# RMS-norm reciprocal square roots moved from VectorE iterations to a GpSimd power, with the scale factors folded into the sums of squares

A Trainium2 kernel in Tile, reviewed for correctness before it was run.

## The reference

~~~python
import math
import jax, jax.numpy as jnp
from jax import lax
import numpy as np
D_MODEL = 1024
BATCH = 1
SEQ = 256
DEPTH = 1
CHUNK = 64
Q_BLOCK = 128
HG_HEADS = 8
HG_DK = 128
HG_DV = D_MODEL // HG_HEADS
HG_KW = HG_HEADS * HG_DK
HG_VW = HG_HEADS * HG_DV
FOX_HEADS = 8
FOX_DH = 128
FOX_W = FOX_HEADS * FOX_DH
MEM_LEN = 256
MEM_HEADS = 4
MEM_DH = D_MODEL // MEM_HEADS
D_FF = 2816
N_BRANCH = 2
EPS = 1e-6
IN_SPLITS = [HG_KW, HG_KW, HG_VW, HG_VW, FOX_W, FOX_W, FOX_W, FOX_HEADS, N_BRANCH * D_MODEL]
IN_COLS = sum(IN_SPLITS)
IN_OFFSETS = list(np.cumsum(IN_SPLITS)[:-1])
kernel_name = "hgrn2_fox_macaron_sandwich_hybrid"
def rmsnorm(x, g):
    x32 = x.astype(jnp.float32)
    y = x32 * lax.rsqrt(jnp.mean(x32 * x32, axis=-1, keepdims=True) + EPS)
    return (y * g.astype(jnp.float32)).astype(x.dtype)
def swiglu(h, w_in, w_down):
    gate, up = jnp.split(h @ w_in, 2, axis=-1)
    return (jax.nn.silu(gate) * up) @ w_down
def hgrn2_chunkwise(q, f_logit, inp, lb):
    B, S = q.shape[0], q.shape[1]
    n = S // CHUNK
    f = lb + (1.0 - lb) * jax.nn.sigmoid(f_logit.astype(jnp.float32))
    logf = jnp.log(f)
    k = 1.0 - f
    q = jax.nn.silu(q.astype(jnp.float32))
    inp = inp.astype(jnp.float32)
    def to_chunks(t):
        return t.reshape(B, n, CHUNK, t.shape[2], t.shape[3]).transpose(1, 0, 3, 2, 4)
    qc, kc, ic = to_chunks(q), to_chunks(k), to_chunks(inp)
    bc = jnp.cumsum(to_chunks(logf), axis=3)
    mask = jnp.tril(jnp.ones((CHUNK, CHUNK), dtype=bool))[:, :, None]
    def step(state, xs):
        qt, kt, it, bt = xs
        diff = bt[:, :, :, None, :] - bt[:, :, None, :, :]
        decay = jnp.exp(jnp.where(mask, diff, -jnp.inf))
        a = jnp.einsum('bhtd,bhsd,bhtsd->bhts', qt, kt, decay)
        o_intra = jnp.einsum('bhts,bhsv->bhtv', a, it)
        o_inter = jnp.einsum('bhtd,bhdv->bhtv', qt * jnp.exp(bt), state)
        b_last = bt[:, :, -1:, :]
        new_state = jnp.exp(b_last[:, :, 0, :])[..., None] * state + jnp.einsum(
            'bhsd,bhsv->bhdv', kt * jnp.exp(b_last - bt), it)
        return new_state, o_intra + o_inter
    s0 = jnp.zeros((B, q.shape[2], HG_DK, HG_DV), jnp.float32)
    _, o = lax.scan(step, s0, (qc, kc, ic, bc))
    return o.transpose(1, 0, 3, 2, 4).reshape(B, S, HG_VW)
def fox_attention(q, k, v, f_logit):
    B, S, H, dh = q.shape
    n_blk = S // Q_BLOCK
    scale = 1.0 / math.sqrt(dh)
    c = jnp.cumsum(jax.nn.log_sigmoid(f_logit.astype(jnp.float32)), axis=1).transpose(0, 2, 1)
    k32 = k.astype(jnp.float32)
    v32 = v.astype(jnp.float32)
    qb = q.astype(jnp.float32).reshape(B, n_blk, Q_BLOCK, H, dh).transpose(1, 0, 3, 2, 4)
    cb = c.reshape(B, H, n_blk, Q_BLOCK).transpose(2, 0, 1, 3)
    kpos = jnp.arange(S)
    def block(args):
        qi, ci, blk = args
        s = jnp.einsum('bhqd,bkhd->bhqk', qi, k32) * scale
        s = s + ci[..., None] - c[:, :, None, :]
        qpos = blk * Q_BLOCK + jnp.arange(Q_BLOCK)
        s = jnp.where(kpos[None, :] <= qpos[:, None], s, -jnp.inf)
        p = jax.nn.softmax(s, axis=-1)
        return jnp.einsum('bhqk,bkhd->bqhd', p, v32)
    o = lax.map(block, (qb, cb, jnp.arange(n_blk)))
    return o.transpose(1, 0, 2, 3, 4).reshape(B, S, H * dh)
def mem_cross_attention(h, mem_n, w_mq, w_mkv, w_mo):
    B, S, _ = h.shape
    q = (h @ w_mq).reshape(B, S, MEM_HEADS, MEM_DH).astype(jnp.float32)
    k, v = jnp.split(mem_n @ w_mkv, 2, axis=-1)
    k = k.reshape(B, MEM_LEN, MEM_HEADS, MEM_DH).astype(jnp.float32)
    v = v.reshape(B, MEM_LEN, MEM_HEADS, MEM_DH).astype(jnp.float32)
    s = jnp.einsum('bqhd,bkhd->bhqk', q, k) * (1.0 / math.sqrt(MEM_DH))
    p = jax.nn.softmax(s, axis=-1)
    o = jnp.einsum('bhqk,bkhd->bqhd', p, v).reshape(B, S, D_MODEL).astype(h.dtype)
    return o @ w_mo
def setup_inputs(seed: int = 0) -> dict:
    key = jax.random.key(seed)
    ks = iter(jax.random.split(key, 40))
    f32 = jnp.float32
    def w(shape, fan_in):
        return jax.random.normal(next(ks), shape, f32) * (fan_in ** -0.5)
    def gain(shape):
        return 1.0 + 0.05 * jax.random.normal(next(ks), shape, f32)
    L, D = DEPTH, D_MODEL
    return {
        "x": jax.random.normal(next(ks), (BATCH, SEQ, D), f32),
        "mem": jax.random.normal(next(ks), (BATCH, MEM_LEN, D), f32),
        "ffn1_pre_g": gain((L, D)),
        "ffn1_w_in": w((L, D, 2 * D_FF), D),
        "ffn1_w_down": w((L, D_FF, D), D_FF),
        "ffn1_post_g": gain((L, D)),
        "mix_pre_g": gain((L, D)),
        "w_in": w((L, D, IN_COLS), D),
        "hg_lb_logits": 0.5 * jax.random.normal(next(ks), (L + 1, HG_HEADS, HG_DK), f32),
        "hg_norm_g": gain((L, HG_VW)),
        "fox_f_bias": 1.0 + 0.5 * jax.random.normal(next(ks), (L, FOX_HEADS), f32),
        "w_branch_a": w((L, HG_VW, D), HG_VW),
        "w_branch_b": w((L, FOX_W, D), FOX_W),
        "b_gate": 0.02 * jax.random.normal(next(ks), (L, N_BRANCH * D), f32),
        "w_out": w((L, D, D), D),
        "mix_post_g": gain((L, D)),
        "mem_pre_g": gain((L, D)),
        "mem_kv_g": gain((L, D)),
        "w_mq": w((L, D, D), D),
        "w_mkv": w((L, D, 2 * D), D),
        "w_mo": w((L, D, D), D),
        "mem_post_g": gain((L, D)),
        "ffn2_pre_g": gain((L, D)),
        "ffn2_w_in": w((L, D, 2 * D_FF), D),
        "ffn2_w_down": w((L, D_FF, D), D_FF),
        "ffn2_post_g": gain((L, D)),
    }
def reference(x, mem, ffn1_pre_g, ffn1_w_in, ffn1_w_down, ffn1_post_g,
              mix_pre_g, w_in, hg_lb_logits, hg_norm_g, fox_f_bias,
              w_branch_a, w_branch_b, b_gate, w_out, mix_post_g,
              mem_pre_g, mem_kv_g, w_mq, w_mkv, w_mo, mem_post_g,
              ffn2_pre_g, ffn2_w_in, ffn2_w_down, ffn2_post_g):
    B, S, D = x.shape
    lb_all = jnp.cumsum(jax.nn.softmax(hg_lb_logits.astype(jnp.float32), axis=0), axis=0)
    for l in range(DEPTH):
        h = rmsnorm(x, ffn1_pre_g[l])
        x = x + 0.5 * rmsnorm(swiglu(h, ffn1_w_in[l], ffn1_w_down[l]), ffn1_post_g[l])
        h = rmsnorm(x, mix_pre_g[l])
        q_a, f_a, i_a, g_a, q_b, k_b, v_b, f_b, gates = jnp.split(h @ w_in[l], IN_OFFSETS, axis=-1)
        o_a = hgrn2_chunkwise(q_a.reshape(B, S, HG_HEADS, HG_DK),
                              f_a.reshape(B, S, HG_HEADS, HG_DK),
                              i_a.reshape(B, S, HG_HEADS, HG_DV), lb_all[l])
        o_a = rmsnorm(o_a.astype(x.dtype), hg_norm_g[l]) * jax.nn.silu(g_a)
        y_a = o_a @ w_branch_a[l]
        o_b = fox_attention(q_b.reshape(B, S, FOX_HEADS, FOX_DH),
                            k_b.reshape(B, S, FOX_HEADS, FOX_DH),
                            v_b.reshape(B, S, FOX_HEADS, FOX_DH),
                            f_b + fox_f_bias[l])
        y_b = o_b.astype(x.dtype) @ w_branch_b[l]
        gate = jax.nn.sigmoid((gates + b_gate[l]).astype(jnp.float32)).reshape(B, S, N_BRANCH, D)
        y = (gate[:, :, 0] * y_a.astype(jnp.float32) + gate[:, :, 1] * y_b.astype(jnp.float32)).astype(x.dtype)
        x = x + rmsnorm(y @ w_out[l], mix_post_g[l])
        h = rmsnorm(x, mem_pre_g[l])
        mem_n = rmsnorm(mem, mem_kv_g[l])
        x = x + rmsnorm(mem_cross_attention(h, mem_n, w_mq[l], w_mkv[l], w_mo[l]), mem_post_g[l])
        h = rmsnorm(x, ffn2_pre_g[l])
        x = x + 0.5 * rmsnorm(swiglu(h, ffn2_w_in[l], ffn2_w_down[l]), ffn2_post_g[l])
    return x
_drawn_inputs = setup_inputs
def setup_inputs(seed=0):
    import zlib
    import numpy as np
    out = dict(_drawn_inputs(seed))
    spreads = {}
    factors = {'b_gate': 8.0, 'ffn2_pre_g': 2.951, 'ffn2_post_g': 4.199}
    for name, (base, spread) in spreads.items():
        noise = np.random.default_rng([zlib.crc32(name.encode()), seed]).standard_normal(out[name].shape)
        drawn = base * np.exp(spread * noise) if base else spread * noise
        out[name] = __import__('jax').numpy.asarray(drawn.astype(out[name].dtype))
    for name, factor in factors.items():
        out[name] = (out[name] * factor).astype(out[name].dtype)
    return out
~~~

## The kernel before

This version passed the check below.

Parts that the change does not touch are left out, as marked.

~~~python
import math
from contextlib import ExitStack, contextmanager
import concourse.bass as bass
import concourse.tile as tile
from concourse import mybir
from concourse.masks import make_identity
from concourse._compat import with_exitstack
F32 = mybir.dt.float32
F32R = mybir.dt.float32r
I32 = mybir.dt.int32
AF = mybir.ActivationFunctionType
ALU = mybir.AluOpType
AX = mybir.AxisListType
P = 128
D = 1024
T = 256
KB = D // P
D_FF = 2816
FC = 256
GF = 344
NFF = D_FF // FC
EPS = 1e-6
SC_RSTD = 0.375
BIG = 1e30
LEVELS = (0, 1, 2, 4, 8, 16, 32)
STAG = 3
L_ACT = 21
L_F1 = 24
L_IA = 36
L_WO = 28
L_MK = 108
L_MO = 21
L_F2 = 44
L_OA = 20
F_T = (8, 26)
F_O = (27, 42)
L_Y = 16
M_O = (24, 36)
R_AT = (18, 52, 86, 120, 160, 206, 252, 298, 344)
WARM = 8
X_AT = 11
_ORDER = [
    ("f1_in", 4 * NFF), ("f1_dn", 2 * NFF),
    ("q_a", 8), ("f_a", 8), ("i_a", 8), ("q_b", 8), ("k_b", 8), ("v_b", 8),
    ("gates", 16), ("br_a", 8), ("br_b", 8), ("w_out", 8),
    ("mk", 8), ("mv", 8), ("mq", 8), ("mo", 8),
    ("f2_in", 4 * NFF), ("f2_dn", 2 * NFF),
]
_AT = {}
_n = 0
for _name, _cnt in _ORDER:
    _AT[_name] = _n
    _n += _cnt
N_UNITS = _n
@with_exitstack
def block_kernel(ctx: ExitStack, tc: tile.TileContext, wts, head_in, gf_in, x_in, mem_in, memT_in, cols, rows, fbias, masks, out):
    nc = tc.nc
    V, S, G, PE = nc.vector, nc.scalar, nc.gpsimd, nc.tensor
    cp = ctx.enter_context(tc.tile_pool(name="consts", bufs=1))
    wp = ctx.enter_context(tc.tile_pool(name="weights", bufs=4))
    mp = ctx.enter_context(tc.tile_pool(name="data", bufs=21))
    sp = ctx.enter_context(tc.tile_pool(name="small", bufs=8))
    dp = ctx.enter_context(tc.tile_pool(name="dram", bufs=1, space=bass.MemoryType.DRAM))
    pp = ctx.enter_context(tc.tile_pool(name="psum", bufs=2, space=bass.MemoryType.PSUM))
    log = []
    def MM(*args, **kw):
        log.append(PE.matmul(*args, **kw).ins)
    @contextmanager
    def after(i):
        with tc.high_priority(), tc.issue_after(log[min(i, len(log) - 1)]):
            yield
    count = [0]
# ... lines 73 to 75 left out
    def m4(shape, dt=F32, n="m"):
        return mp.tile(shape, dt, tag="m4", name=nm(n))
    def s1(n=1, dt=F32, name="s"):
        return sp.tile([P, n], dt, tag=f"s{n}", name=nm(name), bufs=16)
    def acc():
        return pp.tile([P, 512], F32, tag="acc", name=nm("acc"), bufs=4)
    def mm():
        return pp.tile([P, 512], F32, tag="mm", name=nm("mm"), bufs=2)
    def trp():
        return pp.tile([P, 512], F32, tag="tr", name=nm("tr"), bufs=2)
    cache = {}
    loads = []
    def parts_of():
        return [wp.tile([P, D], F32R, tag=t, name=nm(t), bufs=8) for t in ("hi", "lo")]
    def load_split(src, n=512):
        raw = wp.tile([P, D], F32, tag="raw", name=nm("raw"), bufs=4)
        hi, lo = parts_of()
        r, h, l = raw, hi, lo
        if n < 512:
            r, h, l = (p.rearrange("p (k n) -> p k n", k=2)[:, :, :n] for p in (raw, hi, lo))
        loads.append(nc.sync.dma_start(r, src).ins)
        S.copy(h, r)
        V.tensor_tensor(out=l, in0=r, in1=h.bitcast(F32), op=ALU.subtract)
        return hi, lo
    def unit(name, i):
        u = _AT[name] + i
        if u not in cache:
            cache[u] = load_split(wts[u - 4])
        return cache[u]
    def chunk(name, c):
        return [unit(name, 4 * c + i) for i in range(4)]
    def blk(units, kb, n=512):
        hi, lo = units[kb // 2]
        o = (kb % 2) * 512
        return hi[:, o : o + n], lo[:, o : o + n]
    def split(hi, lo, src):
        S.copy(hi, src)
        V.tensor_tensor(out=lo, in0=src, in1=hi.bitcast(F32), op=ALU.subtract)
    class Pair:
        def __init__(self, n=2):
            self.h, self.l = [], []
            for _ in range(n):
                self.more()
        def more(self):
            self.h.append(m4([P, 4, T], F32R, "hT"))
            self.l.append(m4([P, 4, T], F32R, "lT"))
        def hi(self, kb, a=0, b=T):
            return self.h[kb // 4][:, kb % 4, a:b]
        def lo(self, kb, a=0, b=T):
            return self.l[kb // 4][:, kb % 4, a:b]
    def proj_tok(ps, X, units, h, n=512):
        a, b = h * P, h * P + P
        for kb in range(KB):
            wh, wl = blk(units, kb, n)
            MM(ps, X.hi(kb, a, b), wh, start=(kb == 0), stop=False)
            MM(ps, X.hi(kb, a, b), wl, start=False, stop=False)
            MM(ps, X.lo(kb, a, b), wh, start=False, stop=(kb == KB - 1))
    def proj_col(ps, X, units, cb):
        a, b = cb * P, cb * P + P
        for kb in range(KB):
            wh, wl = blk(units, kb)
            MM(ps, wh[:, a:b], X.hi(kb), start=(kb == 0), stop=False)
            MM(ps, wh[:, a:b], X.lo(kb), start=False, stop=False)
            MM(ps, wl[:, a:b], X.hi(kb), start=False, stop=(kb == KB - 1))
    def proj_col2(X, units, cbs):
        ps = mm()
        for j, cb in enumerate(cbs):
            proj_col(ps[:, j * T : (j + 1) * T], X, units, cb)
        return ps.rearrange("p (c t) -> p c t", c=2)
    def bc(a, shape, dim):
        return a.unsqueeze(dim).to_broadcast(shape)
    ones = cp.tile([P, P], F32, name="ones")
    V.memset(ones, 1.0)
    ident = cp.tile([P, P], F32, name="ident")
    make_identity(nc, ident)
    warm = s1(name="warm")
    xs = cp.tile([P, 2, D], F32, name="xs")
    cols_s = cp.tile([P, 64], F32, name="cols_s")
    fb_s = cp.tile([8, 1], F32, name="fb_s")
    masks_s = cp.tile([P, len(LEVELS), 64], I32, name="masks_s")
    junk = cp.tile([P, 512], F32, name="junk")
    G_F1, G_MIX, G_MEM, G_KV, G_F2, G_HG, C_LB = 0, 8, 16, 24, 32, 40, 48
    def rstd_of(s, scaled=True):
        v = s1(name="v")
        V.tensor_scalar(out=v, in0=s[:, 0:1], scalar1=s[:, 1:2], scalar2=D * EPS, op0=ALU.add, op1=ALU.add)
        y = s1(name="y")
        V.tensor_scalar(out=y.bitcast(I32), in0=v.bitcast(I32), scalar1=-0.5, scalar2=1597463007.0, op0=ALU.mult, op1=ALU.add)
        t = s1(name="t")
        V.scalar_tensor_tensor(out=t, in0=v, scalar=y, in1=y, op0=ALU.mult, op1=ALU.mult)
        z = s1(name="y")
        V.scalar_tensor_tensor(out=z, in0=t, scalar=3.0, in1=y, op0=ALU.subtract, op1=ALU.mult)
        t = s1(name="t")
        V.scalar_tensor_tensor(out=t, in0=v, scalar=z, in1=z, op0=ALU.mult, op1=ALU.mult)
        w = s1(name="t")
        V.scalar_tensor_tensor(out=w, in0=t, scalar=40.0 / 3.0, in1=t, op0=ALU.subtract, op1=ALU.mult)
        y = s1(name="y")
        V.scalar_tensor_tensor(out=y, in0=w, scalar=80.0, in1=z, op0=ALU.add, op1=ALU.mult)
        if not scaled:
            return y
        r = s1(name="rstd")
        V.tensor_scalar(out=r, in0=y, scalar1=-SC_RSTD, scalar2=None, op0=ALU.mult)
        return r
    def ssq(dst, src):
        S.activation(junk[:, : src.shape[-1]], src, AF.Square, accum_out=dst)
    def rstd_x(src):
        s = s1(2, name="ss2")
        for j in range(2):
            ssq(s[:, j : j + 1], src[j])
        return rstd_of(s)
    def x_halves(h):
        return [xs[:, h, 0:512], xs[:, h, 512:]]
    def row_of(r2):
        ps = trp()
        for h in range(2):
            dg = sp.tile([P, P], F32, tag="diag", name=nm("diag"), bufs=2)
            V.tensor_scalar(out=dg, in0=ident, scalar1=r2[h], scalar2=None, op0=ALU.mult)
            MM(ps[:, h * P : (h + 1) * P], ones, dg, start=True, stop=True)
        row = sp.tile([P, T], F32, tag="row", name=nm("row"), bufs=2)
        S.copy(row, ps[:, :T])
        return row
    def gain_split(X, kb, src, g, a=0, b=T, first=False):
        gs = cols_s[:, g + kb : g + kb + 1] if isinstance(g, int) else g
        if first:
            V.tensor_scalar(out=X.hi(kb, a, b), in0=src, scalar1=gs, scalar2=None, op0=ALU.mult)
        else:
            S.activation(X.hi(kb, a, b), src, AF.Copy, scale=gs)
        V.scalar_tensor_tensor(out=X.lo(kb, a, b), in0=src, scalar=gs, in1=X.hi(kb, a, b).bitcast(F32), op0=ALU.mult, op1=ALU.subtract)
    def to_T(X, src, h, g, qs=(0, 1)):
        for q in qs:
            ps = trp()
            for j in range(4):
                kb = 4 * q + j
                PE.transpose(ps[:, j * P : (j + 1) * P], src(kb), ident)
            for j in range(4):
                gain_split(X, 4 * q + j, ps[:, j * P : (j + 1) * P], g, h * P, h * P + P)
    def x_blocks(h):
        return lambda kb: xs[:, h, kb * P : (kb + 1) * P]
    def score_psum():
        return [p[:, a * T : (a + 1) * T] for p in (acc(), acc()) for a in range(2)]
    def load_row(i):
        r = m4([P, D], n="grow")
        nc.sync.dma_start(r, rows[i].partition_broadcast(P))
        return r
    def post(ps, h, grow, factor=1.0, store=False):
        s = s1(2, name="ss2")
        ts = []
        for j in range(2):
            ssq(s[:, j : j + 1], ps[j])
            t = sp.tile([P, 512], F32, tag="z2", name=nm("post"), bufs=3)
            V.scalar_tensor_tensor(out=t, in0=ps[j], scalar=-factor * SC_RSTD, in1=grow[:, j * 512 : (j + 1) * 512], op0=ALU.mult, op1=ALU.mult)
            ts.append(t)
        r = rstd_of(s, scaled=False)
        for j, (t, xh) in enumerate(zip(ts, x_halves(h))):
            V.scalar_tensor_tensor(out=xh, in0=t, scalar=r, in1=xh, op0=ALU.mult, op1=ALU.add)
            if store:
                nc.sync.dma_start(out[h * P : (h + 1) * P, j * 512 : (j + 1) * 512], xh)
    def post_last(ps, h, grow, factor):
        s = s1(2, name="ss2")
        ts = []
        for j in range(2):
            ssq(s[:, j : j + 1], ps[j])
            if j == 0:
                sums = s1(name="v")
                V.tensor_scalar(out=sums, in0=s[:, 0:1], scalar1=D * EPS, scalar2=None, op0=ALU.add)
            else:
                y = s1(name="y")
                S.activation(y, s[:, 1:2], AF.Sqrt, bias=sums)
                v = s1(name="v")
                V.tensor_tensor(out=v, in0=s[:, 1:2], in1=sums, op=ALU.add)
            t = sp.tile([P, 512], F32, tag="z2", name=nm("post"), bufs=3)
            V.scalar_tensor_tensor(out=t, in0=ps[j], scalar=-factor * 16.0, in1=grow[:, j * 512 : (j + 1) * 512], op0=ALU.mult, op1=ALU.mult)
            ts.append(t)
        z = s1(name="y")
        V.reciprocal(z, y)
        t = s1(name="t")
        V.scalar_tensor_tensor(out=t, in0=v, scalar=z, in1=z, op0=ALU.mult, op1=ALU.mult)
        r = s1(name="y")
        V.scalar_tensor_tensor(out=r, in0=t, scalar=3.0, in1=z, op0=ALU.subtract, op1=ALU.mult)
        for eng, a, b, queue in ((G, 512, 768, nc.scalar), (V, 0, 512, nc.sync), (V, 768, 1024, nc.sync)):
            xh = xs[:, h, a:b]
            t = ts[a // 512][:, a % 512 : a % 512 + b - a]
            if eng is G:
                S.activation(t, t, AF.Copy, scale=r)
                G.tensor_tensor(out=xh, in0=t, in1=xh, op=ALU.add)
            else:
                V.scalar_tensor_tensor(out=xh, in0=t, scalar=r, in1=xh, op0=ALU.mult, op1=ALU.add)
            queue.dma_start(out[h * P : (h + 1) * P, a:b], xh)
    def ffn(w_in, w_dn, X, r2, n_tok, i_row, first_half, second_half=None):
        acts = {}
        late = []
        ats = {}
        def flush(n):
            if late:
                c = late.pop(0)
                tr = trp()
                trv = tr.rearrange("p (j t) -> p j t", j=2)
                with after(n):
                    for h in range(2):
                        for j in range(2):
                            PE.transpose(trv[:, j, h * P : (h + 1) * P], ats[c, h][:, j * P : (j + 1) * P], ident)
                    split(acts[c][:, 0], acts[c][:, 1], trv)
        def act_evac(ps, c, h):
            sg = sp.tile([P, FC], F32, tag="c1", name=nm("sg"), bufs=7)
            silu = S.activation(sg, ps[:, :FC], AF.Silu, scale=r2[h])
            if c == NFF - 1 and h == 1 and not first_half:
                with tc.issue_after(silu.ins):
                    S.activation(warm, ones[:, 0:1], AF.Sqrt)
            a = sp.tile([P, FC], F32, tag="c1", name=nm("at"), bufs=7)
            V.scalar_tensor_tensor(out=a, in0=ps[:, FC:], scalar=r2[h], in1=sg, op0=ALU.mult, op1=ALU.mult)
            ats[c, h] = a
            if h == 1:
                late.append(c)
        def act_tok(c, h):
            ps = mm()
            proj_tok(ps, X, chunk(w_in, c), h)
            act_evac(ps, c, h)
        def act_first(c, bank):
            u = chunk(w_in, c)
            outs = [bank(), bank()]
            for kb in range(KB):
                wh, wl = blk(u, kb)
                for i in range(3):
                    for h in range(2):
                        a, b = h * P, h * P + P
                        x, w = ((X.hi(kb, a, b), wh), (X.lo(kb, a, b), wh), (X.hi(kb, a, b), wl))[i]
                        MM(outs[h], x, w, start=(kb == 0 and i == 0), stop=(kb == KB - 1 and i == 2))
            return outs
        def down(c, h, cols=((0, 512), (512, 1024))):
            act = acts[c]
            hs = slice(h * P, (h + 1) * P)
            for j in range(2):
                wh, wl = unit(w_dn, 2 * c + j)
                ah, al = act[:, 0, j, hs], act[:, 1, j, hs]
                for lo, up in cols:
                    for i, (a, w) in enumerate(((ah, wh), (ah, wl), (al, wh))):
                        MM(accs[h][lo // 512][:, lo % 512 : lo % 512 + up - lo], a, w[:, lo:up], start=(c == 0 and j == 0 and i == 0), stop=(c == NFF - 1 and j == 1 and i == 2))
        for c in range(n_tok):
            acts[c] = m4([P, 2, 2, T], F32R, "act")
        for h in range(2):
            m = len(log)
            for c in range(n_tok):
                act_tok(c, h)
            if h == 0 and n_tok:
                second_half(m)
        accs = None
        done = 0
        if callable(r2):
            outs = [act_first(c, acc) for c in range(2)]
            r2 = r2()
            for c in range(2):
                acts[c] = m4([P, 2, 2, T], F32R, "act")
                for h in range(2):
                    act_evac(outs[c][h], c, h)
            n_tok = 2
        for c in range(n_tok, NFF):
            acts[c] = m4([P, 2, 2, T], F32R, "act")
            if c == 2 and first_half:
                n = len(log)
                outs = act_first(c, mm)
                for h in range(2):
                    flush(n + L_ACT + 24 * h)
                    act_evac(outs[h], c, h)
            else:
                for h in range(2):
                    n = len(log)
                    act_tok(c, h)
                    if c == 2 or c > NFF - STAG + 1:
                        flush(n + L_ACT)
            if c == 6:
                grow = load_row(i_row)
                if first_half:
                    with tc.issue_after(loads[-1]):
                        nc.sync.dma_start(masks_s, masks)
            if accs is None:
                accs = [[acc(), acc()], [acc(), acc()]]
            while done < min(c - 1, NFF - STAG):
                n = len(log)
                for h in range(2):
# ... lines 354 to 358 left out
        for cut in (left, right):
            for c in range(NFF - STAG, NFF):
                down(c, 0, (cut,))
        flush(m + L_ACT)
        post(accs[0], 0, grow, 0.5, not first_half)
        m = len(log)
        if first_half:
            for c in range(NFF - STAG, NFF):
                down(c, 1)
            first_half(m)
            post(accs[1], 1, grow, 0.5)
        else:
            for cut in (left, right):
                for c in range(NFF - STAG, NFF):
                    down(c, 1, (cut,))
            post_last(accs[1], 1, grow, 0.5)
    X1 = Pair()
    heads = [wp.tile([P, D], F32, tag="raw" if kb < 4 else "extra", name=nm("head"), bufs=4) for kb in range(KB)]
    for kb in range(KB):
        loads.append(nc.sync.dma_start(heads[kb][:, : T + 512 + KB], head_in[kb]).ins)
    warm_last = S.activation(warm, ones[:, 0:1], AF.Silu).ins
    wps = trp()
    for _ in range(WARM):
        MM(wps[:, :P], ones, ones, start=True, stop=True)
    lo_last = warm_last
    for kb in range(KB):
# ... lines 385 to 387 left out
        w = heads[kb][:, T : T + 512]
        with tc.issue_after(lo_last):
            S.copy(hi, w)
        gain_split(X1, kb, heads[kb][:, :T], heads[kb][:, T + 512 + kb : T + 512 + kb + 1], first=kb == 0)
        lo_last = V.tensor_tensor(out=lo, in0=w, in1=hi.bitcast(F32), op=ALU.subtract).ins
    def norm_1():
        with tc.issue_after(loads[X_AT]):
            for h in range(2):
                nc.sync.dma_start(xs[:, h], x_in[:, h])
        with tc.issue_after(loads[-1]):
            nc.sync.dma_start(cols_s, cols)
            nc.sync.dma_start(fb_s, fbias)
        return [rstd_x(x_halves(h)) for h in range(2)]
    X2 = Pair()
    r2 = [None, None]
    def half(X, r, h, g, *ms):
        for i, m in enumerate(ms):
            with after(m):
                to_T(X, x_blocks(h), h, g, (i,) if len(ms) == 2 else (0, 1))
        r[h] = rstd_x(x_halves(h))
    ffn("f1_in", "f1_dn", X1, norm_1, 0, 0, lambda m: half(X2, r2, 0, G_MIX, m + L_F1))
    iv = [m4([P, 2, 512], n="iv") for _ in range(2)]
    for h in range(2):
        m = len(log)
        for c in range(2):
            ps = mm()
            proj_tok(ps, X2, chunk("i_a", c), h)
            iv_last = S.activation(iv[c][:, h, :], ps, AF.Copy, scale=r2[h]).ins
        if h == 0:
            half(X2, r2, 1, G_MIX, m + L_IA)
    row2 = row_of(r2)
    lbv = cp.tile([P, 8], F32, name="lbv")
    olb = cp.tile([P, 8], F32, name="olb")
    l2 = cols_s[:, C_LB : C_LB + 16].rearrange("p (i h) -> p i h", i=2)
    lmx = s1(8, name="lmx")
    V.tensor_tensor(out=lmx, in0=l2[:, 0], in1=l2[:, 1], op=ALU.max)
    le = s1(16, name="le")
    V.tensor_tensor(out=le.rearrange("p (i h) -> p i h", i=2), in0=l2, in1=bc(lmx, [P, 2, 8], 1), op=ALU.subtract)
    with tc.issue_after(iv_last):
        S.activation(le, le, AF.Exp)
    lsum = s1(8, name="lsum")
    V.tensor_tensor(out=lsum, in0=le[:, 0:8], in1=le[:, 8:16], op=ALU.add)
    V.reciprocal(lsum, lsum)
    V.tensor_tensor(out=lbv, in0=le[:, 0:8], in1=lsum, op=ALU.mult)
    V.tensor_scalar(out=olb, in0=lbv, scalar1=-1.0, scalar2=1.0, op0=ALU.mult, op1=ALU.add)
    fT, kT_, qT_ = [], [], []
    for c in range(2):
        u = chunk("f_a", c)
        f, k = m4([P, 4, T], n="f"), m4([P, 4, T], n="k")
        for j in range(2):
            js = slice(2 * j, 2 * j + 2)
            ps = proj_col2(X2, u, (2 * j, 2 * j + 1))
            f_last = V.tensor_tensor(out=f[:, js], in0=ps, in1=bc(row2, [P, 2, T], 1), op=ALU.mult).ins
            S.activation(f[:, js], f[:, js], AF.Sigmoid)
            for i in (2 * j, 2 * j + 1):
                hd = 4 * c + i
                V.tensor_scalar(out=f[:, i], in0=f[:, i], scalar1=olb[:, hd : hd + 1], scalar2=lbv[:, hd : hd + 1], op0=ALU.mult, op1=ALU.add)
        V.tensor_scalar(out=k, in0=f, scalar1=-1.0, scalar2=1.0, op0=ALU.mult, op1=ALU.add)
        fT.append(f)
        kT_.append(k)
    for c in range(2):
        u = chunk("q_a", c)
        q = m4([P, 4, T], n="q")
        for j in range(2):
            js = slice(2 * j, 2 * j + 2)
            ps = proj_col2(X2, u, (2 * j, 2 * j + 1))
            z = sp.tile([P, 2, T], F32, tag="z2", name=nm("z2"), bufs=3)
# ... lines 455 to 458 left out
    masks32 = cp.tile([P, len(LEVELS) - 1, 32], I32, name="masks32")
    with tc.issue_after(f_last):
        V.tensor_tensor(out=masks32, in0=masks_s[:, : len(LEVELS) - 1, 0:32], in1=masks_s[:, : len(LEVELS) - 1, 32:64], op=ALU.bitwise_or)
    def odd(a, m):
        return a.rearrange("p (n i m) -> p n i m", i=2, m=m)[:, :, 1] if m else a
    def odd_even(g, m):
        Qv = qT_[g].rearrange("p h t -> p (h t)").rearrange("p (a i m) -> p a i m", i=2, m=m)[:, :, 1]
        Kv = kT_[g].rearrange("p h t -> p (h t)").rearrange("p (a i m) -> p a i m", i=2, m=m)[:, :, 0]
        return Qv, Kv
    class Rec:
        def __init__(self, g):
# ... lines 470 to 472 left out
            self.T = [self.aux[:, 512:], sp.tile([P, T], F32, tag="tq", name=nm("tq"), bufs=2)]
# ... lines 474 to 477 left out
        def products(self, m):
            K, Q = kT_[self.g], qT_[self.g]
            self.ps = acc()
            if m < 32:
                w = 16 if m else 32
                for i in range(4):
                    for b in range(2):
                        for k in range(4):
                            t0, o = 128 * b + 32 * k, (i * 2 + b) * w
                            MM(self.ps[32 * k : 32 * k + 32, o : o + w], K[:, i, t0 : t0 + 32], odd(Q[:, i, t0 : t0 + 32], m), start=True, stop=True, tile_position=(0, 32 * k))
            elif m == 32:
                for i in range(4):
                    for b in range(2):
                        for c in range(2):
                            t0, o = 128 * b + 64 * c, (i * 2 + b) * 32
                            MM(self.ps[64 * c : 64 * c + 32, o : o + 32], K[:, i, t0 : t0 + 32], Q[:, i, t0 + 32 : t0 + 64], start=True, stop=True, tile_position=(0, 64 * c))
            elif m == 64:
                for i in range(4):
                    for b in range(2):
                        t0 = 128 * b
                        MM(self.ps[64 * b : 64 * b + 64, i * 64 : i * 64 + 64], K[:, i, t0 : t0 + 64], Q[:, i, t0 + 64 : t0 + 128], start=True, stop=True)
            else:
                for i in range(4):
                    MM(self.ps[:, i * P : (i + 1) * P], K[:, i, 0:128], Q[:, i, 128:256], start=True, stop=True)
        def grow(self, m):
            K, Q = kT_[self.g], qT_[self.g]
# ... lines 504 to 520 left out
        def keep(self, m, li):
# ... lines 522 to 531 left out
            elif m == 64:
                for b in range(2):
                    S.copy(AT[0:64, :, b, 64:128], ps[64 * b : 64 * b + 64, :256].rearrange("p (h t) -> p h t", h=4))
            else:
                self.A128 = self.aux[:, 512:].rearrange("p (h t) -> p h t", h=4)
                S.copy(self.A128, ps.rearrange("p (h t) -> p h t", h=4))
    recs = [Rec(0), Rec(1)]
    r0 = len(log)
    Gt = [m4([P, D], n="G") for _ in range(2)]
    zf = [s1(8, name="zf") for _ in range(2)]
    for c in range(3):
        u = [load_split(gf_in[4 * c + i], GF) for i in range(4)]
        n = min(GF, D - c * GF)
        for h in range(2):
            ps = mm()
            proj_tok(ps[:, :GF], X2, u, h, GF)
            sg = sp.tile([P, 512], F32, tag="z2", name=nm("z2"), bufs=3)[:, :n]
            sig_last = S.activation(sg, ps[:, :n], AF.Sigmoid, scale=r2[h]).ins
            V.scalar_tensor_tensor(out=Gt[h][:, c * GF : c * GF + n], in0=ps[:, :n], scalar=r2[h], in1=sg, op0=ALU.mult, op1=ALU.mult)
            if n < GF:
                V.tensor_scalar(out=zf[h], in0=ps[:, n:GF], scalar1=r2[h], scalar2=None, op0=ALU.mult)
    fz = sp.tile([8, T], F32, tag="fz", name="fz", bufs=1)
    fa = sp.tile([8, T], F32, tag="fa", name="fa", bufs=1)
    cc = sp.tile([8, T], F32, tag="fz", name="cc", bufs=1)
    cd = dp.tile([8, T], F32, name="cd")
    def forget(m):
        pf = trp()
        with after(m):
            for h in range(2):
                PE.transpose(pf[0:8, h * P : (h + 1) * P], zf[h], ident)
        V.tensor_scalar(out=fz, in0=pf[0:8, :T], scalar1=fb_s, scalar2=None, op0=ALU.add)
        V.scalar_tensor_tensor(out=fa, in0=fz, scalar=-1.0, in1=fz, op0=ALU.mult, op1=ALU.max)
        with tc.issue_after(sig_last):
            S.activation(fa, fa, AF.Exp, scale=-1.0)
        S.activation(fa, fa, AF.Ln, bias=1.0)
        V.scalar_tensor_tensor(out=fa, in0=fz, scalar=0.0, in1=fa, op0=ALU.min, op1=ALU.subtract)
        V.tensor_tensor_scan(out=cc, data0=ones[0:8, 0:1].to_broadcast([8, T]), data1=fa, initial=0.0, op0=ALU.mult, op1=ALU.add)
        G.dma_start(cd, cc)
    kb_, qb_, vb_ = [], [], []
    for c in range(2):
        for name, lst, sc in (("k_b", kb_, 1.0), ("q_b", qb_, 1.0 / math.sqrt(128.0))):
            u = chunk(name, c)
            t = m4([P, 4, T], n=name)
# ... lines 575 to 579 left out
            lst.append(t)
            if c == 0 and name == "k_b":
                forget(m + 30)
    for li, m in enumerate(LEVELS + (64, 128)):
        with after(r0 + R_AT[li]):
            for r in recs:
                r.products(m)
            for r in recs:
                if m < 128:
                    r.grow(m)
            for r in recs:
                r.keep(m, li)
    ATs, A128s = [r.AT for r in recs], [r.A128 for r in recs]
    OA = Pair()
    for h in range(2):
        ps = [acc(), acc()]
        for hd in range(8):
            g, i = hd // 4, hd % 4
            isl = slice(i * P, (i + 1) * P)
            o = ps[g][:, isl]
            MM(o, ATs[g][:, i, h, :], iv[g][:, h, isl], start=True, stop=(h == 0))
            if h == 1:
                MM(o, A128s[g][:, i, :], iv[g][:, 0, isl], start=False, stop=True)
        r = rstd_x(ps)
        for j in range(2):
# ... lines 605 to 608 left out
    for g in range(2):
# ... lines 610 to 613 left out
        cbm.append(t)
    ct = s1(16, name="ct")
    pc = trp()
    for h in range(2):
# ... lines 618 to 620 left out
    def fox_scores(g):
        k, q = kb_[g], qb_[g]
        for h in range(2):
            ns = P * (h + 1)
            if h == 0:
                pv = trp().rearrange("p (i s) -> p i s", i=4)
                pv = [pv[:, i] for i in range(4)]
                p = sp.tile([P, 4, P], F32, tag="z2", name=nm("p0"), bufs=3)
            else:
                pv = score_psum()
                p = m4([P, 4, T], n="p1")
            mx, sm = s1(4, name="mx"), s1(4, name="sm")
            for i in range(4):
                MM(pv[i], q[:, i, h * P : (h + 1) * P], k[:, i, :ns], start=True, stop=True)
            for i in range(4):
                hd = 4 * g + i
                c1 = ct[:, h * 8 + hd : h * 8 + hd + 1]
                if h == 1:
                    V.scalar_tensor_tensor(out=p[:, i, 0:P], in0=pv[i][:, 0:P], scalar=c1, in1=cbc[:, hd], op0=ALU.add, op1=ALU.subtract)
                ds_ = slice(h * P, (h + 1) * P)
                V.scalar_tensor_tensor(out=p[:, i, ds_], in0=pv[i][:, ds_], scalar=c1, in1=cbm[g][:, i, ds_], op0=ALU.add, op1=ALU.subtract)
            V.tensor_reduce(out=mx, in_=p, axis=AX.X, op=ALU.max, negate=True)
            for i in range(4):
                S.activation(p[:, i], p[:, i], AF.Exp, bias=mx[:, i : i + 1], accum_out=sm[:, i : i + 1])
            V.reciprocal(sm, sm)
            V.tensor_tensor(out=p, in0=p, in1=bc(sm, [P, 4, ns], 2), op=ALU.mult)
            ps_[g, h] = p
    def fox_pT(g):
        pT0 = m4([P, 4, T], n="pT0")
        pT1 = sp.tile([P, 4, P], F32, tag="pT1", name=nm("pT1"), bufs=1)
        for h in range(2):
            for b in range(h + 1):
# ... lines 653 to 656 left out
                if b == 0:
                    S.copy(pT0[:, :, h * P : (h + 1) * P], trv)
                else:
                    V.tensor_copy(pT1, trv)
        pT0s.append(pT0)
        pT1s.append(pT1)
    OB = Pair(0)
    def fox_out(g):
        v, pT0, pT1 = vb_[g], pT0s[g], pT1s[g]
        OB.more()
        for j in range(2):
            po = acc()
            for a in range(2):
                i = 2 * j + a
                isl = slice(i * P, (i + 1) * P)
                MM(po[:, a * T : (a + 1) * T], v[:, 0, isl], pT0[:, i], start=True, stop=False)
                MM(po[:, a * T + P : (a + 1) * T], v[:, 1, isl], pT1[:, i], start=False, stop=True)
            i2 = slice(2 * j, 2 * j + 2)
            split(OB.h[g][:, i2], OB.l[g][:, i2], po.rearrange("p (a t) -> p a t", a=2))
    fox_scores(0)
    fox_scores(1)
    for c in range(2):
        u = chunk("v_b", c)
        t = m4([P, 2, 512], n="v_b")
        for h in range(2):
            ps = mm()
            proj_tok(ps, X2, u, h)
            S.activation(t[:, h, :], ps, AF.Copy, scale=r2[h])
        vb_.append(t)
    for h in range(2):
        with after(len(log) - L_OA * (2 - h)):
            to_T(OA, lambda kb: Gt[h][:, kb * P : (kb + 1) * P], h, G_HG)
    zs = []
    def gates(c):
        u = chunk("gates", c)
        z = m4([P, 2, 512], n="zg")
        brow = wp.tile([P, D], F32, tag="extra", name=nm("brow"), bufs=4)[:, :512]
        with tc.issue_after(loads[-1]):
            nc.sync.dma_start(brow, rows[4 + c // 2, c % 2 * 512 : c % 2 * 512 + 512].partition_broadcast(P))
        for h in range(2):
            ps = mm()
            proj_tok(ps, X2, u, h)
            V.scalar_tensor_tensor(out=z[:, h], in0=ps, scalar=r2[h], in1=brow, op0=ALU.mult, op1=ALU.add)
        zs.append(z)
    m = len(log)
    gates(0)
    for g in range(2):
        with after(m + F_T[g]):
            fox_pT(g)
        with after(m + F_O[g]):
            fox_out(g)
    memT_s = [m4([P, 4, T], n="memT") for _ in range(2)]
    for j in range(2):
        nc.sync.dma_start(memT_s[j], memT_in[:, 4 * j : 4 * j + 4, :])
    M = Pair()
# ... lines 712 to 723 left out
    Y = Pair()
    def y_T(c, h, m):
        tr = trp()
        with after(m):
            for i in range(4):
                PE.transpose(tr[:, i * P : (i + 1) * P], zs[c][:, h, i * P : (i + 1) * P], ident)
            hs = slice(h * P, (h + 1) * P)
            split(Y.h[c][:, :, hs], Y.l[c][:, :, hs], tr.rearrange("p (i t) -> p i t", i=4))
    for c in range(2):
        for name, X, zc in (("br_a", OA, c), ("br_b", OB, 2 + c)):
            u = chunk(name, c)
            for h in range(2):
# ... lines 736 to 738 left out
                proj_tok(ps, X, u, h)
                if zc != c and h == 1:
                    y_T(c, 0, m + L_Y)
                if zc == c and h == 0 and c:
                    y_T(c - 1, 1, m + L_Y)
                V.tensor_tensor(out=z, in0=ps, in1=z, op=ALU.mult)
                if zc != c:
                    za = zs[c][:, h]
                    V.tensor_tensor(out=za, in0=za, in1=z, op=ALU.add)
    def rows_proj(ps, X, name, h, kbs, cols=(0, 1)):
        a, b = h * P, h * P + P
        for kb in kbs:
            wh, wl = unit(name, kb)
            for n in cols:
                ns = slice(n * 512, (n + 1) * 512)
                for i, (xx, w) in enumerate(((X.hi(kb, a, b), wh), (X.hi(kb, a, b), wl), (X.lo(kb, a, b), wh))):
                    MM(ps[n], xx, w[:, ns], start=(kb == 0 and i == 0), stop=(kb == KB - 1 and i == 2))
    X3 = Pair()
    r3 = [None, None]
    po = [[acc(), acc()], [acc(), acc()]]
    m = len(log)
# ... lines 760 to 769 left out
    KM, QM, VM = Pair(0), Pair(0), Pair(0)
    m = len(log)
    for c in range(2):
        u = chunk("mk", c)
        KM.more()
        for j in range(2):
            js = slice(2 * j, 2 * j + 2)
            ps = proj_col2(M, u, (2 * j, 2 * j + 1))
            t = sp.tile([P, 2, T], F32, tag="z2", name=nm("km"), bufs=3)
# ... lines 779 to 789 left out
    def mem_v(c):
        u = chunk("mv", c)
        VM.more()
        for h in range(2):
# ... lines 794 to 796 left out
            vl = VM.l[c].rearrange("p a t -> p (a t)")[:, h * 512 : (h + 1) * 512]
            S.activation(vh, ps, AF.Copy, scale=rm[h])
            V.scalar_tensor_tensor(out=vl, in0=ps, scalar=rm[h], in1=vh.bitcast(F32), op0=ALU.mult, op1=ALU.subtract)
    mem_v(0)
    pT = Pair()
    for h in range(2):
        a, b = h * P, (h + 1) * P
        sc = s1(name="sc")
        V.tensor_scalar(out=sc, in0=r3[h], scalar1=1.0 / 16.0, scalar2=None, op0=ALU.mult)
        pv = score_psum()
        for i in range(4):
            for j in range(2):
                kb = 2 * i + j
                MM(pv[i], QM.hi(kb, a, b), KM.hi(kb), start=(j == 0), stop=False)
                MM(pv[i], QM.hi(kb, a, b), KM.lo(kb), start=False, stop=False)
                MM(pv[i], QM.lo(kb, a, b), KM.hi(kb), start=False, stop=(j == 1))
        mx, sm = s1(4, name="mx"), s1(4, name="sm")
        for i in range(4):
            V.tensor_reduce(out=mx[:, i : i + 1], in_=pv[i], axis=AX.X, op=ALU.max, negate=True)
        V.tensor_scalar(out=mx, in0=mx, scalar1=sc, scalar2=None, op0=ALU.mult)
        p = m4([P, 4, T], n="pm")
        for i in range(4):
            S.activation(p[:, i], pv[i], AF.Exp, bias=mx[:, i : i + 1], scale=sc, accum_out=sm[:, i : i + 1])
        V.reciprocal(sm, sm)
        V.tensor_tensor(out=p, in0=p, in1=bc(sm, [P, 4, T], 2), op=ALU.mult)
# ... lines 822 to 827 left out
    AO = Pair()
# ... lines 829 to 920 left out
def kernel(**inputs):
# ... lines 922 to 925 left out
    for name, a in _layout(inputs).items():
        arrays[f"in_{name}_dram"] = a
        args.append(nc.dram_tensor(f"in_{name}_dram", a.shape, mybir.dt.from_np(a.dtype), kind="ExternalInput").ap())
    args.append(nc.dram_tensor("out_0_dram", (T, D), F32, kind="ExternalOutput").ap())
# ... lines 930 to 934 left out
~~~

## The change

The change shortens every RMS norm in the block. The mean, and the 0.5 residual factor where there is one, are folded into the Square activation's scale. The accumulated value is then already the mean divided by the squared factor, and two GpSimd instructions (add both halves and epsilon, then raise to -0.5) give the scaled reciprocal root. This removes the bit-trick seed and its refinement steps from VectorE. It also drops the Sqrt path and its table warm-up from the last norm, so `post` and `post_last` share one `rstd_of`.

~~~diff
--- before.py
+++ after.py
@@ -19,9 +19,8 @@
 FC = 256
 GF = 344
 NFF = D_FF // FC
 EPS = 1e-6
-SC_RSTD = 0.375
 BIG = 1e30
 LEVELS = (0, 1, 2, 4, 8, 16, 32)
 STAG = 3
 L_ACT = 21
@@ -148,36 +147,24 @@
     V.memset(ones, 1.0)
     ident = cp.tile([P, P], F32, name="ident")
     make_identity(nc, ident)
     warm = s1(name="warm")
+    mhalf = cp.tile([P, 1], F32, name="mhalf")
+    G.memset(mhalf, -0.5)
     xs = cp.tile([P, 2, D], F32, name="xs")
     cols_s = cp.tile([P, 64], F32, name="cols_s")
     fb_s = cp.tile([8, 1], F32, name="fb_s")
     masks_s = cp.tile([P, len(LEVELS), 64], I32, name="masks_s")
     junk = cp.tile([P, 512], F32, name="junk")
     G_F1, G_MIX, G_MEM, G_KV, G_F2, G_HG, C_LB = 0, 8, 16, 24, 32, 40, 48
-    def rstd_of(s, scaled=True):
+    def rstd_of(s, factor=1.0):
         v = s1(name="v")
-        V.tensor_scalar(out=v, in0=s[:, 0:1], scalar1=s[:, 1:2], scalar2=D * EPS, op0=ALU.add, op1=ALU.add)
-        y = s1(name="y")
-        V.tensor_scalar(out=y.bitcast(I32), in0=v.bitcast(I32), scalar1=-0.5, scalar2=1597463007.0, op0=ALU.mult, op1=ALU.add)
-        t = s1(name="t")
-        V.scalar_tensor_tensor(out=t, in0=v, scalar=y, in1=y, op0=ALU.mult, op1=ALU.mult)
-        z = s1(name="y")
-        V.scalar_tensor_tensor(out=z, in0=t, scalar=3.0, in1=y, op0=ALU.subtract, op1=ALU.mult)
-        t = s1(name="t")
-        V.scalar_tensor_tensor(out=t, in0=v, scalar=z, in1=z, op0=ALU.mult, op1=ALU.mult)
-        w = s1(name="t")
-        V.scalar_tensor_tensor(out=w, in0=t, scalar=40.0 / 3.0, in1=t, op0=ALU.subtract, op1=ALU.mult)
-        y = s1(name="y")
-        V.scalar_tensor_tensor(out=y, in0=w, scalar=80.0, in1=z, op0=ALU.add, op1=ALU.mult)
-        if not scaled:
-            return y
+        G.tensor_scalar(out=v, in0=s[:, 0:1], scalar1=s[:, 1:2], scalar2=EPS / factor**2, op0=ALU.add, op1=ALU.add)
         r = s1(name="rstd")
-        V.tensor_scalar(out=r, in0=y, scalar1=-SC_RSTD, scalar2=None, op0=ALU.mult)
+        G.tensor_tensor(out=r, in0=v, in1=mhalf, op=ALU.pow)
         return r
-    def ssq(dst, src):
-        S.activation(junk[:, : src.shape[-1]], src, AF.Square, accum_out=dst)
+    def ssq(dst, src, factor=1.0):
+        S.activation(junk[:, : src.shape[-1]], src, AF.Square, scale=1.0 / (factor * math.sqrt(D)), accum_out=dst)
     def rstd_x(src):
         s = s1(2, name="ss2")
         for j in range(2):
             ssq(s[:, j : j + 1], src[j])
@@ -219,39 +206,26 @@
     def post(ps, h, grow, factor=1.0, store=False):
         s = s1(2, name="ss2")
         ts = []
         for j in range(2):
-            ssq(s[:, j : j + 1], ps[j])
+            ssq(s[:, j : j + 1], ps[j], factor)
             t = sp.tile([P, 512], F32, tag="z2", name=nm("post"), bufs=3)
-            V.scalar_tensor_tensor(out=t, in0=ps[j], scalar=-factor * SC_RSTD, in1=grow[:, j * 512 : (j + 1) * 512], op0=ALU.mult, op1=ALU.mult)
+            V.tensor_tensor(out=t, in0=ps[j], in1=grow[:, j * 512 : (j + 1) * 512], op=ALU.mult)
             ts.append(t)
-        r = rstd_of(s, scaled=False)
+        r = rstd_of(s, factor)
         for j, (t, xh) in enumerate(zip(ts, x_halves(h))):
             V.scalar_tensor_tensor(out=xh, in0=t, scalar=r, in1=xh, op0=ALU.mult, op1=ALU.add)
             if store:
                 nc.sync.dma_start(out[h * P : (h + 1) * P, j * 512 : (j + 1) * 512], xh)
     def post_last(ps, h, grow, factor):
         s = s1(2, name="ss2")
         ts = []
         for j in range(2):
-            ssq(s[:, j : j + 1], ps[j])
-            if j == 0:
-                sums = s1(name="v")
-                V.tensor_scalar(out=sums, in0=s[:, 0:1], scalar1=D * EPS, scalar2=None, op0=ALU.add)
-            else:
-                y = s1(name="y")
-                S.activation(y, s[:, 1:2], AF.Sqrt, bias=sums)
-                v = s1(name="v")
-                V.tensor_tensor(out=v, in0=s[:, 1:2], in1=sums, op=ALU.add)
+            ssq(s[:, j : j + 1], ps[j], factor)
             t = sp.tile([P, 512], F32, tag="z2", name=nm("post"), bufs=3)
-            V.scalar_tensor_tensor(out=t, in0=ps[j], scalar=-factor * 16.0, in1=grow[:, j * 512 : (j + 1) * 512], op0=ALU.mult, op1=ALU.mult)
+            V.tensor_tensor(out=t, in0=ps[j], in1=grow[:, j * 512 : (j + 1) * 512], op=ALU.mult)
             ts.append(t)
-        z = s1(name="y")
-        V.reciprocal(z, y)
-        t = s1(name="t")
-        V.scalar_tensor_tensor(out=t, in0=v, scalar=z, in1=z, op0=ALU.mult, op1=ALU.mult)
-        r = s1(name="y")
-        V.scalar_tensor_tensor(out=r, in0=t, scalar=3.0, in1=z, op0=ALU.subtract, op1=ALU.mult)
+        r = rstd_of(s, factor)
         for eng, a, b, queue in ((G, 512, 768, nc.scalar), (V, 0, 512, nc.sync), (V, 768, 1024, nc.sync)):
             xh = xs[:, h, a:b]
             t = ts[a // 512][:, a % 512 : a % 512 + b - a]
             if eng is G:
@@ -275,12 +249,9 @@
                             PE.transpose(trv[:, j, h * P : (h + 1) * P], ats[c, h][:, j * P : (j + 1) * P], ident)
                     split(acts[c][:, 0], acts[c][:, 1], trv)
         def act_evac(ps, c, h):
             sg = sp.tile([P, FC], F32, tag="c1", name=nm("sg"), bufs=7)
-            silu = S.activation(sg, ps[:, :FC], AF.Silu, scale=r2[h])
-            if c == NFF - 1 and h == 1 and not first_half:
-                with tc.issue_after(silu.ins):
-                    S.activation(warm, ones[:, 0:1], AF.Sqrt)
+            S.activation(sg, ps[:, :FC], AF.Silu, scale=r2[h])
             a = sp.tile([P, FC], F32, tag="c1", name=nm("at"), bufs=7)
             V.scalar_tensor_tensor(out=a, in0=ps[:, FC:], scalar=r2[h], in1=sg, op0=ALU.mult, op1=ALU.mult)
             ats[c, h] = a
             if h == 1:
~~~

## The check

The check is the build for the chip, then a run in the instruction-level simulator with its race detector on. The run must end, and the outputs must be finite and agree with the reference within bounds. The ways it can end:

A. it passes
B. a data race: two accesses to the same memory (SBUF, PSUM or DRAM) that nothing orders, a PSUM bank conflict among them
C. a semaphore race: a wait that different increments can meet, or an increment or clear that is not ordered with a wait and can change what the wait sees
D. deadlock or hang: instructions wait on each other for ever, whether the build finds the cycle, the simulator stops, or the run times out
E. NaN or inf turns up in an output or on the way
F. wrong values: finite, but they differ from the reference by more than the check allows
G. a read of memory that was never written or still holds another tile's data, or an access out of bounds
H. the build refuses the kernel: no space, an operand or instruction that the hardware rules do not allow, or a check of the builder such as low-precision accumulation
I. the chip stops the program with an error

## The review, before the run

**Algebra.** `ssq` squares `x / (factor * sqrt(1024))`, so the two accumulator columns sum to mean / factor². `rstd_of` adds `EPS / factor**2`, and the power -0.5 gives factor / sqrt(mean + EPS). The old code, at its fixed point, had z = -2y, t = 4 and w = -37.33. That gave (42.67)(-2y) = -85.33y, and `-SC_RSTD` turned it into 32y, which is the same quantity because 32 = sqrt(1024).

**Signs.** In `post` the old t carried `-factor * SC_RSTD` against a negative r, and in `post_last` it carried `-factor * 16.0` against r = -2z. Both are now plain `ps[j] * grow` against a positive r that already holds the factor. Factor 0.5 reaches both `ssq` and `rstd_of` in each function. No factor is lost or applied twice.

**Rounding.** The Square scale is 1/32 or 1/16, an exact power of two. v is positive because epsilon is added, so the power sees no zero or negative base. The operand order is `in0=v, in1=mhalf`, that is v to the -0.5.

**Uninitialised reads.** `mhalf` is a constant tile of one column, fully written by `G.memset(mhalf, -0.5)` before any norm. Both columns of `s` are written by `accum_out` before `s[:, 0:1]` and `s[:, 1:2]` are read. v and r are written whole.

**Ordering.** The chain is ScalarE (`ssq`) to GpSimd (v, r) to VectorE or ScalarE (`scalar=r`, `scale=r2[h]`). Every link goes through a pool tile, so the framework emits the waits. The GpSimd-to-GpSimd link from v to r is also a tracked dependency. Each partition's value stays on its own core.

**Engine rules.** `s`, `v`, `mhalf` and `r` are all SBUF, so GpSimd never touches PSUM, which the Trainium skill's page "PSUM — Partial Sum Buffer" forbids. The new `V.tensor_tensor(out=t, in0=ps[j], in1=grow...)` has exactly one PSUM input. All operands start at partition 0 and are fp32.

**Slots.** Tag `s1` has 16 slots. `rstd_of` now takes 2 tiles instead of 8, or 7 unscaled, and `post_last` also takes fewer. Live r tiles stay few. The `z2` tiles are still 2 per `post` with 3 slots. They wait on r, and r needs no further `z2` tile, so no cycle appears.

**GpSimd queue.** It also carries `G.dma_start(cd, cc)` and the add in `post_last`. None of these feeds an earlier norm. No `rstd_of` call in the code shown sits inside an `issue_after` block tied to GpSimd.

**ScalarE tables.** No Sqrt remains in the changed functions, so removing the warm-up is harmless. `warm` is still written by the Silu at the start and is never read.

**SBUF space.** `mhalf` adds one small padded column. The visible pools are large (24 weight tiles and 21 data tiles of 4 KiB each), so space is tight, but one column is unlikely to tip it.

**Hidden callers.** The memory norm and the `w_out` projection lie in omitted lines. A leftover `scaled=` argument or `SC_RSTD` would raise an error at build. An unscaled sum of squares made there by other means would give wrong values. The visible pattern goes through `rstd_x` and `post`, whose defaults match.

**Least trusted place.** `G.tensor_tensor(out=r, in0=v, in1=mhalf, op=ALU.pow)` rests on the builder and the chip's rules accepting a power on GpSimd in the tensor-tensor form. Nothing else in the file uses that opcode. The constant tile, used where an immediate would be simpler, suggests this form was chosen because it is the accepted one. The simulated power should be accurate to about fp32.

Chances: A 0.84, B 0.01, C 0.01, D 0.02, E 0.01, F 0.03, G 0.01, H 0.06, I 0.01.

Forecast: A

## The result

The version passed the check. It also gave the right result on a Trainium2 chip.

## An earlier try

An earlier version of this change was refused by the build:

~~~text
AssertionError: tensor_scalar on nc.gpsimd: op0=pow and op1=mult must each be one of bypass, add, subtract, mult, max, min, is_equal, is_gt, is_ge, is_le, is_lt, the Pool engine's TENSOR_SCALAR op set (neuron-cc: NCC_IXCG966 "Instruction engine check failed (Pool)"; a bit-vector op pair is a Vector-engine-only form there, NCC_IBIR766). not_equal and the bit-vector ops run on nc.vector.tensor_scalar; divide, pow, mod and abs_max on neither engine's tensor_scalar
  line 309, in ffn: r2 = r2()
  line 385, in norm_1: return [rstd_x(x_halves(h)) for h in range(2)]
  line 169, in rstd_x: return rstd_of(s)
  line 161, in rstd_of: G.tensor_scalar(out=r, in0=v, scalar1=-0.5, scalar2=factor * math.sqrt(D), op0=ALU.pow, op1=ALU.mult)
~~~

From that version to this one:

~~~diff
--- before.py
+++ after.py
@@ -142,32 +142,34 @@
             proj_col(ps[:, j * T : (j + 1) * T], X, units, cb)
         return ps.rearrange("p (c t) -> p c t", c=2)
     def bc(a, shape, dim):
         return a.unsqueeze(dim).to_broadcast(shape)
     ones = cp.tile([P, P], F32, name="ones")
     V.memset(ones, 1.0)
     ident = cp.tile([P, P], F32, name="ident")
     make_identity(nc, ident)
     warm = s1(name="warm")
+    mhalf = cp.tile([P, 1], F32, name="mhalf")
+    G.memset(mhalf, -0.5)
     xs = cp.tile([P, 2, D], F32, name="xs")
     cols_s = cp.tile([P, 64], F32, name="cols_s")
     fb_s = cp.tile([8, 1], F32, name="fb_s")
     masks_s = cp.tile([P, len(LEVELS), 64], I32, name="masks_s")
     junk = cp.tile([P, 512], F32, name="junk")
     G_F1, G_MIX, G_MEM, G_KV, G_F2, G_HG, C_LB = 0, 8, 16, 24, 32, 40, 48
     def rstd_of(s, factor=1.0):
         v = s1(name="v")
-        G.tensor_scalar(out=v, in0=s[:, 0:1], scalar1=s[:, 1:2], scalar2=D * EPS, op0=ALU.add, op1=ALU.add)
+        G.tensor_scalar(out=v, in0=s[:, 0:1], scalar1=s[:, 1:2], scalar2=EPS / factor**2, op0=ALU.add, op1=ALU.add)
         r = s1(name="rstd")
-        G.tensor_scalar(out=r, in0=v, scalar1=-0.5, scalar2=factor * math.sqrt(D), op0=ALU.pow, op1=ALU.mult)
+        G.tensor_tensor(out=r, in0=v, in1=mhalf, op=ALU.pow)
         return r
-    def ssq(dst, src):
-        S.activation(junk[:, : src.shape[-1]], src, AF.Square, accum_out=dst)
+    def ssq(dst, src, factor=1.0):
+        S.activation(junk[:, : src.shape[-1]], src, AF.Square, scale=1.0 / (factor * math.sqrt(D)), accum_out=dst)
     def rstd_x(src):
         s = s1(2, name="ss2")
         for j in range(2):
             ssq(s[:, j : j + 1], src[j])
         return rstd_of(s)
     def x_halves(h):
         return [xs[:, h, 0:512], xs[:, h, 512:]]
     def row_of(r2):
         ps = trp()
@@ -199,49 +201,36 @@
         return [p[:, a * T : (a + 1) * T] for p in (acc(), acc()) for a in range(2)]
     def load_row(i):
         r = m4([P, D], n="grow")
         nc.sync.dma_start(r, rows[i].partition_broadcast(P))
         return r
     def post(ps, h, grow, factor=1.0, store=False):
         s = s1(2, name="ss2")
         ts = []
         for j in range(2):
-            ssq(s[:, j : j + 1], ps[j])
+            ssq(s[:, j : j + 1], ps[j], factor)
             t = sp.tile([P, 512], F32, tag="z2", name=nm("post"), bufs=3)
             V.tensor_tensor(out=t, in0=ps[j], in1=grow[:, j * 512 : (j + 1) * 512], op=ALU.mult)
             ts.append(t)
         r = rstd_of(s, factor)
         for j, (t, xh) in enumerate(zip(ts, x_halves(h))):
             V.scalar_tensor_tensor(out=xh, in0=t, scalar=r, in1=xh, op0=ALU.mult, op1=ALU.add)
             if store:
                 nc.sync.dma_start(out[h * P : (h + 1) * P, j * 512 : (j + 1) * 512], xh)
     def post_last(ps, h, grow, factor):
         s = s1(2, name="ss2")
         ts = []
         for j in range(2):
-            ssq(s[:, j : j + 1], ps[j])
-            if j == 0:
-                sums = s1(name="v")
-                V.tensor_scalar(out=sums, in0=s[:, 0:1], scalar1=D * EPS, scalar2=None, op0=ALU.add)
-            else:
-                y = s1(name="y")
-                S.activation(y, s[:, 1:2], AF.Sqrt, bias=sums)
-                v = s1(name="v")
-                V.tensor_tensor(out=v, in0=s[:, 1:2], in1=sums, op=ALU.add)
+            ssq(s[:, j : j + 1], ps[j], factor)
             t = sp.tile([P, 512], F32, tag="z2", name=nm("post"), bufs=3)
-            V.scalar_tensor_tensor(out=t, in0=ps[j], scalar=-factor * 16.0, in1=grow[:, j * 512 : (j + 1) * 512], op0=ALU.mult, op1=ALU.mult)
+            V.tensor_tensor(out=t, in0=ps[j], in1=grow[:, j * 512 : (j + 1) * 512], op=ALU.mult)
             ts.append(t)
-        z = s1(name="y")
-        V.reciprocal(z, y)
-        t = s1(name="t")
-        V.scalar_tensor_tensor(out=t, in0=v, scalar=z, in1=z, op0=ALU.mult, op1=ALU.mult)
-        r = s1(name="y")
-        V.scalar_tensor_tensor(out=r, in0=t, scalar=3.0, in1=z, op0=ALU.subtract, op1=ALU.mult)
+        r = rstd_of(s, factor)
         for eng, a, b, queue in ((G, 512, 768, nc.scalar), (V, 0, 512, nc.sync), (V, 768, 1024, nc.sync)):
             xh = xs[:, h, a:b]
             t = ts[a // 512][:, a % 512 : a % 512 + b - a]
             if eng is G:
                 S.activation(t, t, AF.Copy, scale=r)
                 G.tensor_tensor(out=xh, in0=t, in1=xh, op=ALU.add)
             else:
                 V.scalar_tensor_tensor(out=xh, in0=t, scalar=r, in1=xh, op0=ALU.mult, op1=ALU.add)
             queue.dma_start(out[h * P : (h + 1) * P, a:b], xh)
@@ -255,22 +244,19 @@
                 tr = trp()
                 trv = tr.rearrange("p (j t) -> p j t", j=2)
                 with after(n):
                     for h in range(2):
                         for j in range(2):
                             PE.transpose(trv[:, j, h * P : (h + 1) * P], ats[c, h][:, j * P : (j + 1) * P], ident)
                     split(acts[c][:, 0], acts[c][:, 1], trv)
         def act_evac(ps, c, h):
             sg = sp.tile([P, FC], F32, tag="c1", name=nm("sg"), bufs=7)
-            silu = S.activation(sg, ps[:, :FC], AF.Silu, scale=r2[h])
-            if c == NFF - 1 and h == 1 and not first_half:
-                with tc.issue_after(silu.ins):
-                    S.activation(warm, ones[:, 0:1], AF.Sqrt)
+            S.activation(sg, ps[:, :FC], AF.Silu, scale=r2[h])
             a = sp.tile([P, FC], F32, tag="c1", name=nm("at"), bufs=7)
             V.scalar_tensor_tensor(out=a, in0=ps[:, FC:], scalar=r2[h], in1=sg, op0=ALU.mult, op1=ALU.mult)
             ats[c, h] = a
             if h == 1:
                 late.append(c)
         def act_tok(c, h):
             ps = mm()
             proj_tok(ps, X, chunk(w_in, c), h)
             act_evac(ps, c, h)
~~~

## Which parts matter

Each of these was run through the same check:

- the change without its part at lines 23 to 23 (from `SC_RSTD = 0.375`) of the kernel before: passed the check

## Why

**The operation the build accepts.** The riskiest line is `G.tensor_tensor(out=r, in0=v, in1=mhalf, op=ALU.pow)`, and the earlier try decides why it has this form. There the same root was `G.tensor_scalar(... scalar1=-0.5, scalar2=factor * math.sqrt(D), op0=ALU.pow, op1=ALU.mult)`. The build refused it at the first norm traced, in `norm_1`. The message says pow runs on "neither engine's tensor_scalar" and lists add among the permitted ops. The remaining `G.tensor_scalar` uses add and add, so it stays inside that set.

**Why the scale had to move.** The refused instruction did two jobs, a power and a multiplication by factor times sqrt(D). The accepted form carries one operation, so the multiplication needed another place. It went into `scale=1.0 / (factor * math.sqrt(D))` in `ssq`, with epsilon becoming `EPS / factor**2`.

**The numbers.** The Trainium skill's page "ScalarE: Activation LUTs" gives an activation as the function of scale times input plus bias, so the scale is squared too. The two accumulators then add to mean / factor², and the power -0.5 gives factor / sqrt(mean + EPS). With D = 1024 the scale is 1/32, or 1/16 for factor 0.5. The old fixed point, -85.33y times -0.375, was the same 32y.

**Signs.** In `post` and `post_last` the old roots were negative and the old products carried `-factor * SC_RSTD` or `-factor * 16.0`. Both `post` and `post_last` now use a plain `ps[j]` times `grow` product with a positive r.

**Slips to look for (not run).**
- Leaving the factor out of `ssq` in `post` would drop the 0.5, so the branch would be added at twice its size.
- Leaving it out of `rstd_of` alone would only change epsilon from 4e-6 to 1e-6 in that sum, a far smaller error.
- Keeping either old negative multiplier with the positive root would subtract the branch.
- Swapping `in0` and `in1` would raise -0.5 to the power v.

**Ordering.** `mhalf` is written by `G.memset(mhalf, -0.5)` before any norm is traced. Both columns of `s` come from `accum_out`, v from the add, and r from the power. All are pool tiles, so the framework orders ScalarE, GpSimd and the readers of r. The v-to-r step also reads only the partitions that the same GpSimd core wrote.

**Slots and queues.** `rstd_of` first writes v and then r, two tiles of the 16-slot tag where there were seven or eight. In `post` and `post_last` the root is issued before the instructions that release the two `z2` tiles. It needs no further `z2` slot, so no cycle forms. The GpSimd add in `post_last` comes after the root it depends on.

**The deleted constant.** Keeping `SC_RSTD = 0.375` also passed, so its removal is neutral. The full version passed without it, so no code traced in the build reads that name.

**Not settled.** No run shows the error margin of the power, whether it is faster than the VectorE steps, or whether `mhalf` as one column was the only workable operand shape. Callers in the omitted lines are covered by the pass and the chip result, not by reading.

## On a chip

The simulator's pass leaves open whether GpSimd's power on silicon is close enough to the simulated one; the stated result settles that for this kernel on the inputs run, since it also gave the right result on a Trainium2 chip. Time gained and numerical margin on the chip rest on nothing shown.

## The review in hindsight

The forecast was right. Two steps decided it. The first was the algebra worked with numbers: the old fixed point at 32y against the new factor / sqrt(mean + EPS), together with the sign check in both `post` and `post_last`.

The second was the choice of least trusted place. The review named the tensor-tensor power and reasoned that "The constant tile, used where an immediate would be simpler, suggests this form was chosen because it is the accepted one." The earlier try bears this out: the immediate form was refused and the constant-tile form followed. The line named as least trusted is the one whose earlier form the build had refused; the 0.06 for a build refusal was not tied to that line alone.

One small overstatement remains. "Nothing else in the file uses that opcode" speaks for the whole file although parts of it are omitted; only the code shown supports it. The `G.tensor_scalar` with add and add was also never singled out under engine rules, although it is new on that engine too; the refusal message shows that its ops are in the permitted set.

## What to carry to other kernels

When arithmetic moves to another engine, check each operation against the set that engine accepts for that instruction form; here the build refused pow in GpSimd's `tensor_scalar` and accepted it in GpSimd's `tensor_tensor`. When a fused scale must leave an instruction, follow it to its new place and work the result out with numbers, remembering that a scale inside a Square activation is squared and that epsilon must be rescaled with the sum. When a root changes sign or normalisation, check every consumer's multiplier.
